# A change to a kernel

A Trainium2 kernel in Tile. Each change is traced through the code before it is run; then its result is given, and at the end why.

## The inputs

From the reference program:

~~~python
D_MODEL = 1024
BATCH = 1
SEQ = 2048
DEPTH = 1
MIX_WIDTH = D_MODEL
HG_HEADS = 4
HG_DK = 128
HG_DV = 128
HG_KEY_WIDTH = HG_HEADS * HG_DK
HG_VAL_WIDTH = HG_HEADS * HG_DV
HG_CHUNK = 64
ATT_HEADS = 8
ATT_KV_HEADS = 2
ATT_GROUP = ATT_HEADS // ATT_KV_HEADS
ATT_HD = 64
ATT_Q_WIDTH = ATT_HEADS * ATT_HD
ATT_KV_WIDTH = ATT_KV_HEADS * ATT_HD
WINDOW = 128
ATT_BLOCK = 128
HG_COLS = 2 * HG_KEY_WIDTH + 2 * HG_VAL_WIDTH
ATT_COLS = ATT_Q_WIDTH + 2 * ATT_KV_WIDTH
IN_COLS = HG_COLS + ATT_COLS
D_FF = 2816
CONV_W = 3
EPS = 1e-6
kernel_name = "hymba_hgrn2_swa_sink_convffn"
_drawn_inputs = setup_inputs
def setup_inputs(seed: int = 0) -> dict:
    key = jax.random.key(seed)
    ks = jax.random.split(key, 16)
    f32 = jnp.float32
    nrm = lambda k, shape, s: jax.random.normal(k, shape, f32) * s
    return {
        "x": jax.random.normal(ks[0], (BATCH, SEQ, D_MODEL), f32),
        "norm_mix_w": 1.0 + nrm(ks[1], (DEPTH, D_MODEL), 0.02),
        "w_in": nrm(ks[2], (DEPTH, D_MODEL, IN_COLS), D_MODEL ** -0.5),
        "b_attn": nrm(ks[3], (DEPTH, ATT_COLS), 0.02),
        "lb_logits": nrm(ks[4], (DEPTH + 1, HG_KEY_WIDTH), 0.1),
        "hg_norm_w": 1.0 + nrm(ks[5], (DEPTH, HG_DV), 0.02),
        "sinks": nrm(ks[6], (DEPTH, ATT_HEADS), 0.5),
        "w_out": nrm(ks[7], (DEPTH, MIX_WIDTH, D_MODEL), MIX_WIDTH ** -0.5),
        "norm_ffn_w": 1.0 + nrm(ks[8], (DEPTH, D_MODEL), 0.02),
        "w_gate": nrm(ks[9], (DEPTH, D_MODEL, D_FF), D_MODEL ** -0.5),
        "w_up": nrm(ks[10], (DEPTH, D_MODEL, D_FF), D_MODEL ** -0.5),
        "conv_w": nrm(ks[11], (DEPTH, CONV_W, D_FF), CONV_W ** -0.5),
        "conv_b": nrm(ks[12], (DEPTH, D_FF), 0.02),
        "w_down": nrm(ks[13], (DEPTH, D_FF, D_MODEL), D_FF ** -0.5),
        "final_norm_w": 1.0 + nrm(ks[14], (D_MODEL,), 0.02),
    }
def setup_inputs(seed=0):
    import zlib
    import numpy as np
    out = dict(_drawn_inputs(seed))
    spreads = {}
    factors = {'norm_mix_w': 2.805,
     'b_attn': 12.252,
     'hg_norm_w': 5.616,
     'sinks': 64.0,
     'norm_ffn_w': 4.266,
     'conv_b': 5.941,
     'final_norm_w': 23.56}
    for name, (base, spread) in spreads.items():
        noise = np.random.default_rng([zlib.crc32(name.encode()), seed]).standard_normal(out[name].shape)
        drawn = base * np.exp(spread * noise) if base else spread * noise
        out[name] = __import__('jax').numpy.asarray(drawn.astype(out[name].dtype))
    for name, factor in factors.items():
        out[name] = (out[name] * factor).astype(out[name].dtype)
    return out
~~~

## The kernel

This version passes the check below. Parts that the changes do not touch are left out, as marked.

~~~python
import math
from contextlib import ExitStack
import concourse.bass as bass
import concourse.tile as tile
from concourse import mybir
from concourse._compat import with_exitstack
F32 = mybir.dt.float32
F32R = mybir.dt.float32r
U32 = mybir.dt.uint32
I32 = mybir.dt.int32
AF = mybir.ActivationFunctionType
ALU = mybir.AluOpType
AX = mybir.AxisListType
PSUM = bass.MemoryType.PSUM
P = 128
D = 1024
KT = D // P
S = 2048
HALF = 1024
NH = S // HALF
TT = HALF // P
NB = HALF // 512
HG = 4
ATT_J = 4
HD = 64
FF = 2816
FT = FF // P
EPS = 1e-6
PIECES = [2, 2, 2, 2, 2, 1]
GA = 1152
OPS = ["B11", "T1", "B21", "T2", "T3", "B22", "T4"]
QUADS = ["A11", "A12", "A21", "A22"]
PRODUCTS = [("P1", "A11", "B11"), ("P5", "S1", "T1"), ("P6", "S2", "T2"), ("P3", "S4", "B22"),
            ("P7", "S3", "T3"), ("P2", "A12", "B21"), ("P4", "A22", "T4")]
AFTER = {2: 'po'}
UP_AFTER = 'T2'
ORDER = ("f0 q0 l0 qa0 v0 s0 f1 p0 sc0 w0 pv0 q1 l1 qa1 pw0 g0 s1 qa2 sc1 w1 m4 f2 pv1 g1 p1 m1 q2 pw1 l2 "
         "sc2 v1 m0 pv2 qa3 s2 p2 pw2 f3 m6 q3 l3 m5 sc3 g2 pv3 pw3 m2 g3 s3 p3").split()
LEVELS = [1, 2, 4, 8, 16, 32, 64]
NEG = -1.0e30
UT = 7
RAW = 3
VB = 2
@with_exitstack
def hymba_layer(ctx: ExitStack, tc: tile.TileContext, a: dict, out: bass.AP, rows_out: bass.AP):
    nc = tc.nc
    def pool(name, bufs=1, space=None, stack=ctx, **kw):
        if space is not None:
            kw["space"] = space
        return stack.enter_context(tc.tile_pool(name=name, bufs=bufs, **kw))
    cp = pool("const")
    xp = pool("x")
    wp = pool("w")
    hp = pool("h")
    sp = pool("small", bufs=2)
    dp = pool("dram", space=bass.MemoryType.DRAM)
    mmp = pool("mm", bufs=4, space=PSUM)
    hgp = pool("hgp", bufs=2, space=PSUM)
    atp = pool("atp", bufs=2, space=PSUM)
    spaces = {"mm": mmp, "hg": hgp, "at": atp}
    def ps(kind, name):
        return spaces[kind].tile([P, 512], F32, tag=kind, name=name)
    aux = ("hg", "at")
    def halves():
        return [(b, slice(b * 512, (b + 1) * 512)) for b in range(NB)]
    nmw = cp.tile([P, 16], F32, name="nmw")[:, 0:KT]
    nc.scalar.dma_start(nmw, a["norm_mix_w"])
    ones = cp.tile([P, P], F32, name="ones")
    nc.vector.memset(ones, 1.0)
    ident = cp.tile([P, P], F32, name="ident")
    state = cp.tile([P, HG, P], F32, name="state")
    warm = cp.tile([P, 32], F32, name="warm")[:, 0:1]
    nc.scalar.activation(warm, ones[:, 0:1], AF.Tanh)
    nc.gpsimd.memset(ident, 1.0)
    nc.gpsimd.affine_select(out=ident, in_=ident, compare_op=ALU.is_equal, fill=0.0,
                            base=0, pattern=[[-1, P]], channel_multiplier=1)
    halo = cp.tile([P, FT, 2], F32, name="halo")
    nc.vector.memset(halo, 0.0)
    kc = cp.tile([P, 2, P], F32R, name="kcarry")
    vc = cp.tile([P, P], F32, name="vcarry")
    class C:
        pass
    marks = {}
    def constants():
        C.own = cp.tile([P, P], F32, name="own")
        C.ownT = cp.tile([P, P], F32, name="ownT")
        C.prevT = cp.tile([P, P], F32, name="prevT")
        for t, op, sgn in ((C.own, ALU.is_ge, 1), (C.ownT, ALU.is_ge, -1), (C.prevT, ALU.is_gt, 1)):
            nc.gpsimd.memset(t, 1.0)
            nc.gpsimd.affine_select(out=t, in_=t, compare_op=op, fill=0.0, base=0,
                                    pattern=[[-sgn, P]], channel_multiplier=sgn)
        C.lmask = {}
        for m in LEVELS[:5]:
            t = cp.tile([P, 2, 64], F32, name=f"lmask{m}")
            nb = 64 // m
            nc.gpsimd.memset(t, 1.0)
            for side in range(2):
                ts = t[:, side]
                nc.gpsimd.affine_select(out=ts, in_=ts, compare_op=ALU.is_ge, fill=0.0, base=-side * m,
                                        pattern=[[-2 * m, nb], [0, m]], channel_multiplier=1)
                nc.gpsimd.affine_select(out=ts, in_=ts, compare_op=ALU.is_ge, fill=0.0, base=m - 1 + side * m,
                                        pattern=[[2 * m, nb], [0, m]], channel_multiplier=-1)
            C.lmask[m] = t
        battn = C.battn = cp.tile([P, 6], F32, name="battn")
        nc.sync.dma_start(battn, a["b_attn"])
        C.bq = cp.tile([P, ATT_J], F32, name="bq")
        nc.vector.tensor_scalar(C.bq, battn[:, 0:ATT_J], 0.125, None, op0=ALU.mult)
        C.hgw = cp.tile([P, 1], F32, name="hgw")
        nc.sync.dma_start(C.hgw, a["hg_norm_w"])
        nc.vector.tensor_scalar(C.hgw, C.hgw, 0.5, None, op0=ALU.mult)
        C.sinkb = cp.tile([P, ATT_J, 2], F32, name="sinkb")
        nc.sync.dma_start(C.sinkb.rearrange("p j k -> p (j k)"), a["sinks"].to_broadcast([P, 8]))
        C.nfw = cp.tile([P, KT], F32, name="nfw")
        nc.sync.dma_start(C.nfw, a["norm_ffn_w"])
        C.fnw = cp.tile([P, KT], F32, name="fnw")
        nc.sync.dma_start(C.fnw, a["final_norm_w"])
        C.cw = cp.tile([P, FT, 4], F32, name="cw")
        nc.sync.dma_start(C.cw, a["conv"])
        lbl = cp.tile([P, 2, HG], F32, name="lbl")
        nc.sync.dma_start(lbl, a["lb_logits"])
        lbm = cp.tile([P, HG], F32, name="lbm")
        nc.vector.tensor_tensor(lbm, lbl[:, 0], lbl[:, 1], op=ALU.max)
        lbe = cp.tile([P, 2, HG], F32, name="lbe")
        nc.vector.tensor_tensor(lbe, lbl, lbm.unsqueeze(1).to_broadcast([P, 2, HG]), op=ALU.subtract)
        nc.scalar.activation(lbe, lbe, AF.Exp)
        nc.vector.tensor_tensor(lbm, lbe[:, 0], lbe[:, 1], op=ALU.add)
        nc.vector.reciprocal(lbm, lbm)
        C.lb = cp.tile([P, HG], F32, name="lb")
        nc.vector.tensor_tensor(C.lb, lbe[:, 0], lbm, op=ALU.mult)
        C.omlb = cp.tile([P, HG], F32, name="omlb")
        nc.vector.tensor_scalar(C.omlb, C.lb, -0.5, 0.5, op0=ALU.mult, op1=ALU.add)
        nc.vector.tensor_scalar(C.lb, C.lb, 0.5, 0.5, op0=ALU.mult, op1=ALU.add)
    made = []
    def sums(dst, acc):
        n = acc.shape[-1] // P
        for c0 in range(0, n, 4):
            k = min(4, n - c0)
            st = ps(aux[c0 // 4 % 2], "pst")
            for c in range(k):
                nc.tensor.transpose(st[:, c * P:(c + 1) * P], acc[:, (c0 + c) * P:(c0 + c + 1) * P], ident)
            nc.vector.tensor_reduce(dst[:, c0:c0 + k], st[:, 0:k * P].rearrange("p (c t) -> p c t", c=k),
                                    axis=AX.X, op=ALU.add)
    def rsqrt(ss, n, scale, keep=None):
        ms = sp.tile([P, n], F32, tag=f"ms{n}", name="ms")
        if keep:
            sums(ms, ss)
            ss = ms
        nc.vector.tensor_scalar(ms, ss, scale, EPS, op0=ALU.mult, op1=ALU.add)
        y = sp.tile([P, n], F32, tag=f"y{n}{keep}", name="y")
        yi = y.bitcast(I32)
        nc.vector.tensor_scalar(yi, ms.bitcast(I32), 1, None, op0=ALU.logical_shift_right)
        nc.vector.tensor_scalar(yi, yi, -1.0, float(0x5F3759DF), op0=ALU.mult, op1=ALU.add)
        nc.vector.tensor_scalar(ms, ms, -0.5, None, op0=ALU.mult)
        t = sp.tile([P, n], F32, tag=f"t{n}", name="t")
        for _ in range(3):
            nc.vector.tensor_tensor(t, y, y, op=ALU.mult)
            nc.vector.tensor_tensor(t, t, ms, op=ALU.mult)
            made.append(nc.vector.scalar_tensor_tensor(y, t, 1.5, y, op0=ALU.add, op1=ALU.mult))
        return y
    def raw4(src):
        t = wp.tile([P, D], F32, tag="raw", name="raw", bufs=RAW)
        if src is not None:
            nc.sync.dma_start(t, src)
        return t
    def prep(src, slots=False, parts=(slice(0, D),)):
        raw = raw4(None)
        hi, lo = [hp.tile([P, D], F32R, tag="m", name=f"w{t}", bufs=KT) if slots else
                  wp.tile([P, D], F32R, tag=t, name=f"w{t}", bufs=2) for t in ("hi", "lo")]
        for c in parts:
            nc.sync.dma_start(raw[:, c], src[:, c])
            nc.scalar.copy(hi[:, c], raw[:, c])
            nc.vector.tensor_tensor(lo[:, c], raw[:, c], hi[:, c].bitcast(F32), op=ALU.subtract)
        return hi, lo
    def unit(src, X, name, order=range(KT), kind="mm", then={}, in_turn=False):
        hi, lo = src if isinstance(src, tuple) else prep(src)
        o = [ps(aux[b] if kind == "aux" else kind, f"{name}{b}") for b in range(NB)]
        order = list(order)
        for both in [[h] for h in halves()] if in_turn else [halves()]:
            for i, kt in enumerate(order):
                if i in then:
                    then[i]()
                wh, wl = hi[:, kt * P:(kt + 1) * P], lo[:, kt * P:(kt + 1) * P]
                xh, xl = X[kt]
                for w, x, f, l in ((wh, xh, kt == order[0], False), (wh, xl, False, False),
                                   (wl, xh, False, kt == order[-1])):
                    for b, bs in both:
                        nc.tensor.matmul(o[b], w, x[:, bs], start=f, stop=l)
        return o
    def new_x():
        return (xp.tile([P, HALF], F32R, tag="xh", name="XH", bufs=KT),
                xp.tile([P, HALF], F32R, tag="xl", name="XL", bufs=KT))
    def split(src, w=None, eng=None, dst=None):
        h, l = dst or new_x()
        if w is None:
            nc.scalar.copy(h, src)
            (eng or nc.vector).tensor_tensor(l, src, h.bitcast(F32), op=ALU.subtract)
        else:
            nc.scalar.activation(h, src, AF.Identity, scale=w)
            nc.vector.scalar_tensor_tensor(l, src, w, h.bitcast(F32), op0=ALU.mult, op1=ALU.subtract)
        return h, l
    class Stats:
        def __init__(self, acc, sq=None, eng=None, k=0):
            self.acc, self.sq, self.eng, self.k = acc, sq, eng or [nc.vector], k
        def halves(self):
            n = self.acc.shape[-1] // 2
            return [Stats(self.acc[:, i * n:(i + 1) * n], self.sq, self.eng, self.k) for i in range(2)]
        def add(self, src):
            t = self.acc if self.k == 0 else self.sq()[:, 0:src.shape[-1]] if self.sq else src
            nc.scalar.activation(t, src, AF.Square)
            if self.k:
                self.eng[self.k % len(self.eng)].tensor_tensor(self.acc, self.acc, t, op=ALU.add)
            self.k += 1
        def inverse(self, keep):
            n = self.acc.shape[-1]
            nt = n // P
            self.rs = rsqrt(self.acc, nt, 1.0 / D, keep)
            return made[-1]
        def spread(self, bank=None):
            n = self.acc.shape[-1]
            w = min(n, 512)
            for b in range(n // w):
                pb = ps(aux[b % 2 if bank is None else bank], "pinv")[:, 0:w]
                for c in range(w // P):
                    i = b * w // P + c
                    nc.tensor.transpose(pb[:, c * P:(c + 1) * P], self.rs[:, i:i + 1].to_broadcast([P, P]), ident)
                if bank is not None:
                    return pb
                nc.scalar.copy(self.acc[:, b * w:(b + 1) * w], pb)
    def inv_tile():
        return xp.tile([P, HALF], F32, tag="inv", name="invb", bufs=1)
    def slot(name):
        return hp.tile([P, HALF], F32, tag="m", name=name, bufs=KT)
    def load(hf, X, stage):
        st = Stats(inv_tile())
        for kt in range(KT):
            x = stage()
            X.append(new_x())
            nc.sync.dma_start(x, a["xP"][kt, :, hf * HALF:(hf + 1) * HALF])
            split(x, nmw[:, kt:kt + 1], dst=X[kt])
            st.add(x)
            yield st
    def load_first(X, W):
# ... lines 243 to 245 left out
        W += [[wp.tile([P, D], F32R, tag=t, name=f"w{t}", bufs=2) for t in ("hi", "lo")] for _ in range(2)]
        def weights(n):
            for u, c0, c1 in todo.pop(n, ()):
                c = slice(c0, c1)
                hi, lo = W[u]
                nc.sync.dma_start(raws[u][:, c], a["w_att"][ATT_J + u][:, c])
                nc.scalar.copy(hi[:, c], raws[u][:, c])
                nc.vector.tensor_tensor(lo[:, c], raws[u][:, c], hi[:, c].bitcast(F32), op=ALU.subtract)
        weights(0)
        for kt in range(KT):
            x = slot("x")
            X.append(new_x())
            for c in [bs for _, bs in halves()] if kt == 0 else [slice(0, HALF)]:
                nc.sync.dma_start(x[:, c], a["xP"][kt, :, c])
                split(x[:, c], nmw[:, kt:kt + 1], dst=[t[:, c] for t in X[kt]])
            weights(kt + 1)
            wait.append(x)
# ... lines 263 to 267 left out
    def first_unit(X, W, i, then={}, kind="mm"):
        return unit(tuple(W[i]) if W else a["w_att"][ATT_J + i], X, "kv", kind=kind, then=then)
    def blocks(t, turn=False):
        v = t.rearrange("p (g r) -> p g r", r=32)
        return v[:, :, ::-1] if turn else v
    def across(t, base, dims):
        v = t[:, :]
        return bass.AP(v.tensor, v.offset + base, [list(v.ap[0])] + dims)
    def rows(kv):
        return slice(kv * HD, (kv + 1) * HD)
    def att_keys(hf, kv, invb, p):
        KS = p.tile([P, 2, P + HALF], F32R, name="KS")
        V = p.tile([P, 1 + TT, P], F32, name="V")
# ... lines 281 to 283 left out
        kT, vT = [p.tile([P, HALF], F32, tag="f", name=n, bufs=2) for n in ("kT", "vT")]
# ... lines 285 to 294 left out
            pv = ps("at", "pv")
# ... lines 296 to 303 left out
    def attend(hf, j, X, invb, KS, V, mix, p):
# ... lines 305 to 312 left out
        for g in range(NB):
            sc = p.tile([P, 2, 4, P], F32, tag="sc", name="sc", bufs=2)
            gs = slice(g * 512, (g + 1) * 512)
            for kv in range(2):
                r, other = rows(kv), rows(1 - kv)
                qh, ql = [p.tile([P, 512], F32R, tag="pp", name=n, bufs=4) for n in ("qh", "ql")]
# ... lines 319 to 322 left out
                for i0 in (0, 2):
                    pb = ps("at", "psc")
                    first = hf == 0 and g == 0 and i0 == 0
                    for i in range(2):
                        n = g * 4 + i0 + i
                        w0 = 1 if first and i == 0 else 0
                        o = pb[:, i * 256 + w0 * P:(i + 1) * 256]
                        ks = slice((n + w0) * P, (n + 2) * P)
                        for t, qx in enumerate((qh, ql)):
                            nc.tensor.matmul(o, qx[:, (i0 + i) * P:(i0 + i + 1) * P], KS[:, kv, ks],
# ... lines 333 to 342 left out
            m = p.tile([P, 2, 4], F32, tag="mx", name="m", bufs=2)
# ... lines 344 to 347 left out
            es = p.tile([P, 2, 4], F32, tag="es", name="es", bufs=2)
            nc.vector.tensor_tensor(es, sk, m, op=ALU.subtract)
            nc.vector.tensor_scalar(m, m, -1.0, None, op0=ALU.mult)
            den = p.tile([P, 2, 4], F32, tag="den", name="den", bufs=2)
# ... lines 352 to 361 left out
        for g, sc in enumerate(scs):
            pm = []
            for kv in range(2):
                pm.append([p.tile([P, 4, P], F32, tag="pp", name=n, bufs=4) for n in ("po", "pp")])
                pt = ps("at", "ppt")
# ... lines 367 to 371 left out
            oT = ps("at", "poT")
# ... lines 373 to 391 left out
    def hgrn(hf, h, X, invb, vs, WG, gates, mix, p, fu=None):
        fu = fu or unit(a["w_f"][h], X, "f")
        f = p.tile([P, HALF], F32, tag="f", name="f", bufs=2)
        for b, bs in halves():
            nc.vector.tensor_tensor(f[:, bs], fu[b], invb[:, bs], op=ALU.mult)
            nc.scalar.activation(f[:, bs], f[:, bs], AF.Tanh, scale=0.5)
        yield
        qu = unit(a["w_q"][h], X, "hq")
        q = slot(f"hg{h}")
        for b, bs in halves():
            nc.vector.scalar_tensor_tensor(q[:, bs], qu[b], 128.0 ** -0.5, invb[:, bs], op0=ALU.mult, op1=ALU.mult)
        nc.vector.tensor_scalar(f, f, C.omlb[:, h:h + 1], C.lb[:, h:h + 1], op0=ALU.mult, op1=ALU.add)
        yield
        K = p.tile([P, HALF], F32, tag="K", name="K", bufs=2)
        nc.vector.tensor_scalar(K, f, -1.0, 1.0, op0=ALU.mult, op1=ALU.add)
        Q = p.tile([P, HALF], F32, tag="Q", name="Q", bufs=2)
        nc.vector.tensor_tensor(Q, q, f, op=ALU.mult)
        ST = p.tile([P, TT, P], F32, tag="t4", name="ST", bufs=2)
        nc.gpsimd.memset(ST[rows(1), :, 0:64], 0.0)
        pd = ps("hg", "pdiag")
        for c in range(TT):
            for k in range(2):
                ts = slice(c * P + k * 64, c * P + (k + 1) * 64)
                nc.tensor.matmul(pd[rows(k), c * 64:(c + 1) * 64], K[:, ts], q[:, ts], start=True, stop=True)
        for k in range(2):
            r = rows(k)
            nc.vector.tensor_tensor(ST[r, :, r], pd[r].rearrange("p (c t) -> p c t", t=64),
                                    ident[r, r].unsqueeze(1).to_broadcast([64, TT, 64]), op=ALU.mult)
        late = ORDER.index(f"p{h}") < ORDER.index(f"g{h}")
        def gate():
            gu = unit(WG.get(h, a["w_g"][h]), X, "g")
            s = p.tile([P, HALF], F32, tag="f", name="sg", bufs=2)
            t = p.tile([P, HALF], F32, tag="f", name="ug", bufs=2) if late else q
            for b, bs in halves():
                nc.vector.tensor_tensor(blocks(t[:, bs], b), blocks(gu[b]), blocks(invb[:, bs]), op=ALU.mult)
                nc.scalar.activation(s[:, bs], t[:, bs], AF.Tanh, scale=0.5)
                if late:
                    nc.vector.tensor_tensor(q[:, bs], q[:, bs], t[:, bs], op=ALU.mult)
                nc.vector.scalar_tensor_tensor(q[:, bs], s[:, bs], 1.0, q[:, bs], op0=ALU.add, op1=ALU.mult)
        gates[h] = gate
        F = f
        for m in LEVELS:
            nb = HALF // (2 * m)
            pl = ps("hg", "plev")
            if m < 32:
                n, nu = 64 // m, TT // 2
                far, near = [[512 - m, 2], [P, nu], [2 * m, n], [1, m]], [[512 + m, 2], [P, nu], [2 * m, n], [1, m]]
                G = p.tile([P, 512], F32, tag="G", name="G", bufs=2)
                nc.scalar.copy(across(G, 0, [[m, 2], [P, nu], [2 * m, n], [1, m]]), across(K, 0, near))
                for u in range(nu):
                    marks[m] = nc.tensor.matmul(across(pl, u * 64, [[256, 2], [1, 64]]), G[:, u * P:(u + 1) * P],
                                                across(Q, u * P + m, [far[0]] + far[2:]), start=True, stop=True)
                nf = P // m
                Kv, Qv = across(K, 0, near), across(Q, m, far)
                Fk = across(F, 1, [[4 * nf - 1, 2], [nf, nu], [2, n], [0, m]])
                Fq = across(F, 0, [[4 * nf + 1, 2], [nf, nu], [2, n], [0, m]])
                nc.vector.tensor_tensor(Kv, Kv, Fk, op=ALU.mult)
                nc.vector.tensor_tensor(Qv, Qv, Fq, op=ALU.mult)
            else:
                Qv = Q.rearrange("p (b w m) -> p b w m", w=2, m=m)
                Kv = K.rearrange("p (b w m) -> p b w m", w=2, m=m)
                for c in range(TT):
                    for s0 in range(0, P, 2 * m):
                        o = pl[s0:s0 + m, c * m:(c + 1) * m] if m < 64 else pl[rows(c % 2), c // 2 * m:(c // 2 + 1) * m]
                        nc.tensor.matmul(o, K[:, c * P + s0:c * P + s0 + m],
                                         Q[:, c * P + s0 + m:c * P + s0 + 2 * m], start=True, stop=True)
                Fv = F.rearrange("p (b w) -> p b w", w=2)
                nc.vector.tensor_tensor(Qv[:, :, 1], Qv[:, :, 1], Fv[:, :, 0:1].to_broadcast([P, nb, m]), op=ALU.mult)
                nc.vector.tensor_tensor(Kv[:, :, 0], Kv[:, :, 0], Fv[:, :, 1:2].to_broadcast([P, nb, m]), op=ALU.mult)
            Fv = F.rearrange("p (b w) -> p b w", w=2)
            Fn = p.tile([P, max(nb, 16)], F32, tag=f"F{m}", name=f"F{m}", bufs=1)[:, 0:nb]
            nc.vector.tensor_tensor(Fn, Fv[:, :, 0], Fv[:, :, 1], op=ALU.mult)
            F = Fn
            if m < 32:
                mk = C.lmask[m].bitcast(U32).rearrange("p s t -> p (s t)")
                nc.vector.copy_predicated(across(ST.rearrange("p c t -> p (c t)"), m, far),
                                          across(mk, 0, [[64, 2], [0, nu], [m, n], [1, m]]),
                                          pl.rearrange("p (s u b m) -> p s u b m", s=2, u=nu, m=m))
                continue
            if m == 64:
                for k in range(2):
                    nc.scalar.copy(ST[0:m].rearrange("p (c k) t -> p c k t", k=2)[:, :, k, m:],
                                   pl[rows(k), 0:TT // 2 * m].rearrange("p (c m) -> p c m", m=m))
                continue
            for s0 in range(0, P, 2 * m):
                nc.scalar.copy(ST[s0:s0 + m, :, s0 + m:s0 + 2 * m],
                               pl[s0:s0 + m, 0:TT * m].rearrange("p (c m) -> p c m", c=TT))
        yield
        v = vs[h]
        kept = TT if hf + 1 < NH else TT - 1
        Kn = p.tile([P, TT, P], F32, tag="t4", name="Kn", bufs=2)
        for b in range(NB):
            pk = ps("hg", "pkn")
            n = min(4, kept - 4 * b)
            for i in range(n):
                c = slice((b * 4 + i) * P, (b * 4 + i + 1) * P)
                nc.tensor.transpose(pk[:, i * P:(i + 1) * P], K[:, c], ident)
            nc.scalar.copy(Kn[:, 4 * b:4 * b + n].rearrange("p a b -> p (a b)"), pk[:, 0:n * P])
        SS = p.tile([P, TT, P], F32, tag="SS", name="SS", bufs=1)
        for b in range(NB):
            pu = ps("hg", "pu")
            for c in range(4 * b, min(4 * b + 4, kept)):
                i = c % 4
                marks["pu"] = nc.tensor.matmul(pu[:, i * P:(i + 1) * P], Kn[:, c], v[:, c], start=True, stop=True)
            for c in range(4 * b, min(4 * b + 4, kept)):
                i = c % 4
                if hf == 0 and c == 0:
                    nc.vector.tensor_copy(SS[:, 0], pu[:, 0:P])
                    continue
                prev = state[:, h] if c == 0 else SS[:, c - 1]
                nc.vector.scalar_tensor_tensor(SS[:, c], prev, F[:, c:c + 1], pu[:, i * P:(i + 1) * P],
                                               op0=ALU.mult, op1=ALU.add)
        yield
        g = q
        on = p.tile([P, TT, P], F32, tag="t4", name="on", bufs=2)
        ss = p.tile([P, TT], F32, tag="ss", name="ss", bufs=2)
        po = [ps("hg", "po") for _ in range(NB)]
        for c in range(TT):
            cs = slice(c * P, (c + 1) * P)
            prev = state[:, h] if c == 0 else SS[:, c - 1]
            o = po[c // 4][:, c % 4 * P:(c % 4 + 1) * P]
            empty = hf == 0 and c == 0
            marks["po"] = nc.tensor.matmul(o, ST[:, c], v[:, c], start=True, stop=empty)
            if not empty:
                marks["po"] = nc.tensor.matmul(o, Q[:, cs], prev, start=False, stop=True)
            nc.scalar.activation(on[:, c], o, AF.Square, accum_out=ss[:, c:c + 1])
        rs = rsqrt(ss, TT, 1.0 / P)
        if h == HG - 1:
            mix[h] = new_x()
        else:
            mix[h] = g
        for b, bs in halves():
            nc.vector.tensor_tensor(on[:, 4 * b:4 * b + 4], po[b].rearrange("p (i t) -> p i t", i=4),
                                    rs[:, 4 * b:4 * b + 4].unsqueeze(2).to_broadcast([P, 4, P]), op=ALU.mult)
        for b, bs in halves():
            pt = ps("hg", "pot")
            for i in range(4):
                nc.tensor.transpose(pt[:, i * P:(i + 1) * P], on[:, 4 * b + i], ident)
            if late:
                nc.scalar.activation(blocks(q[:, bs]), blocks(pt, b), AF.Identity, scale=C.hgw)
            else:
                nc.vector.scalar_tensor_tensor(blocks(g[:, bs]), blocks(pt, b), C.hgw, blocks(g[:, bs]),
                                               op0=ALU.mult, op1=ALU.mult)
            if h == HG - 1:
                hi, lo = mix[h]
                nc.scalar.copy(hi[:, bs], g[:, bs])
                nc.vector.tensor_tensor(lo[:, bs], g[:, bs], hi[:, bs].bitcast(F32), op=ALU.subtract)
        if hf + 1 < NH:
            nc.vector.tensor_copy(state[:, h], SS[:, TT - 1])
        yield
    def project_v(hf, pr, X, rs, p):
        v = [p.tile([P, TT, P], F32, tag="v", name="v", bufs=VB) for _ in range(2)]
        parts = [prep(a["w_v"][pr, s]) for s in range(2)]
        for tt in range(TT):
            o = ps("mm", "pvv")
            t = slice(tt * P, (tt + 1) * P)
            for kt in range(KT):
                hi, lo = parts[kt // 4]
                xh, xl = X[kt]
                c = slice((kt % 4) * 256, (kt % 4 + 1) * 256)
                nc.tensor.matmul(o[:, 0:256], xh[:, t], hi[:, c], start=kt == 0, stop=False)
                nc.tensor.matmul(o[:, 0:256], xl[:, t], hi[:, c], start=False, stop=False)
                nc.tensor.matmul(o[:, 0:256], xh[:, t], lo[:, c], start=False, stop=kt == KT - 1)
            for i in range(2):
                nc.scalar.activation(v[i][:, tt], o[:, i * P:(i + 1) * P], AF.Identity, scale=rs[:, tt:tt + 1])
        return v
    def split_into(h, l, src, eng=None):
        nc.scalar.copy(h, src)
        return (eng or nc.vector).tensor_tensor(l, src, h.bitcast(F32), op=ALU.subtract)
    class Operands:
        def __init__(self, p):
            self.p, self.t = p, {}
        def get(self, op, i):
            if (op, i // 2) not in self.t:
                if op in ("B11", "T1", "B21"):
                    pl, tags, n = self.p, ("xh2", "xl2"), 6
                else:
                    pl, tags, n = xp, ("xh", "xl"), KT
                self.t[op, i // 2] = [pl.tile([P, 2, 512], F32R, tag=t, name=op, bufs=n) for t in tags]
            h, l = self.t[op, i // 2]
            return h[:, i % 2], l[:, i % 2]
    def out_proj(hf, M, p):
        order = [0, 4, 1, 5, 2, 6, 7, 3]
        lo, hi = slice(0, 512), slice(512, HALF)
        acc = inv_tile()
        st = Stats(acc)
        sts = [Stats(acc[:, bs], lambda: p.tile([P, 512], F32, tag="ut", name="sq", bufs=UT)) for _, bs in halves()]
        ops = Operands(p)
        ops.get("B11", 0)
        kept, v = [], []
        W = [prep(a["w_out"][d], d == 2) for d in range(3)]
        first = None
        for d in range(KT):
            t = slot(f"h{d}")
            nc.sync.dma_start(t, a["xT"][d, :, hf * HALF:(hf + 1) * HALF])
            if d == KT - 2:
                W += [prep(a["w_out"][k]) for k in (d, d + 1)]
                first = prep_pair(a["w_gate"][0], a["w_gate"][1],
                                  lambda n, shape=[P, D]: p.tile(shape, F32R, tag="dd" if n == "dd" else "ga", name=n,
                                                                 bufs=1 if n == "dd" else 2),
                                  lambda n: p.tile([P, 512], F32, tag="ut", name=n, bufs=UT))
            if d >= len(W):
                W.append(prep(a["w_out"][d]))
            with tc.issue_after(marks[AFTER[d]].ins) if d in AFTER else ExitStack():
                o = unit(W[d], M, "pop", order, "at" if d == 2 else "mm", in_turn=d == KT - 1)
            if d < 2:
                W.append(prep(a["w_out"][3 + d]))
            k = dp.tile([P, HALF], F32, name=f"keep{hf}{d}")
            kept.append(k)
            u = v[d - 4] if d >= 4 else None
            w = [t[:, bs] if d < KT - 1 else p.tile([P, 512], F32, tag="ut", name="v7", bufs=UT) for _, bs in halves()]
            for b, bs in halves():
                nc.vector.tensor_tensor(t[:, bs], t[:, bs], o[b], op=ALU.add)
                sts[b].add(t[:, bs])
                nc.sync.dma_start(k[:, bs], t[:, bs])
                nc.scalar.activation(w[b], t[:, bs], AF.Identity, scale=C.nfw[:, d:d + 1])
                if d >= 4 and b == 0:
                    split_into(*ops.get("B21", d - 4), w[0])
            v.append(t)
            if d < 4:
                split_into(*ops.get("B11", d), t[:, lo])
                t1 = p.tile([P, 512], F32, tag="ut", name="t1", bufs=UT)
                nc.vector.tensor_tensor(t1, t[:, hi], t[:, lo], op=ALU.subtract)
                split_into(*ops.get("T1", d), t1)
                continue
            nc.vector.tensor_tensor(u[:, hi], w[1], u[:, hi], op=ALU.subtract)
            nc.vector.tensor_tensor(u[:, lo], u[:, hi], u[:, lo], op=ALU.add)
            nc.vector.tensor_tensor(w[0], w[0], u[:, lo], op=ALU.subtract)
        for op, base, part in (("T2", 0, lo), ("T3", 0, hi), ("B22", 4, hi), ("T4", 4, lo)):
            for i in range(4):
                marks[op] = split_into(*ops.get(op, i),
                                       w[op == "B22"] if base + i == KT - 1 else v[base + i][:, part])
        return kept, ops, st, first
    def prep_pair(src1, src2, home=None, ut=None, raws=None):
        r1, r2 = raws or (raw4(src1), raw4(src2))
        lo, hi = slice(0, 512), slice(512, D)
        def ring():
            return (wp.tile([P, D], F32R, tag="hi", name="whi", bufs=2),
                    wp.tile([P, D], F32R, tag="lo", name="wlo", bufs=2))
        def m(name, shape=[P, D], dt=F32R):
            return hp.tile(shape, dt, tag="m", name=name, bufs=KT)
        A = None if home else ring()
        if A:
            split_into(*A, r1)
        if home:
            S1, S2, S4 = [ut(n) for n in ("S1", "S2", "S4")]
        else:
            S = m("S", [P, D], F32)
            S1, S2, S4 = S[:, lo], S[:, hi], r1[:, hi]
        B = Sh, Sl = [(home or m)(n) for n in ("Sh", "Sl")]
        nc.vector.tensor_tensor(S1, r2[:, lo], r2[:, hi], op=ALU.add)
        nc.vector.tensor_tensor(S2, S1, r1[:, lo], op=ALU.subtract)
        nc.vector.tensor_tensor(r2[:, lo], r1[:, lo], r2[:, lo], op=ALU.subtract)
        nc.vector.tensor_tensor(S4, r1[:, hi], S2, op=ALU.subtract)
        if home:
            split_into(Sh[:, hi], Sl[:, hi], S2)
            split_into(Sh[:, lo], Sl[:, lo], S1)
        else:
            split_into(Sh, Sl, S)
        if not A:
            A = ring()
            split_into(*A, r1)
        R = ring()
        split_into(*R, r2)
        dd = (home or m)("dd" if home else "S4", [P, 2, 512])
        split_into(dd[:, 0], dd[:, 1], S4)
        cut = lambda t, c: (t[0][:, c], t[1][:, c])
        return {"A11": cut(A, lo), "A12": cut(A, hi), "S1": cut(B, lo), "S2": cut(B, hi),
                "S3": cut(R, lo), "A22": cut(R, hi), "S4": (dd[:, 0], dd[:, 1])}
    def pair_unit(W, ops, p, evac, then={}, ahead=False):
        def prod(o, w, t, more=False):
            wh, wl = W[w]
            then.pop(w, lambda: None)()
            for i in range(4):
                xh, xl = ops.get(t, i)
                ws = slice(i * P, (i + 1) * P)
                nc.tensor.matmul(o, wh[:, ws], xh, start=i == 0 and not more, stop=False, skip_group_check=more)
                nc.tensor.matmul(o, wh[:, ws], xl, start=False, stop=False, skip_group_check=more)
                nc.tensor.matmul(o, wl[:, ws], xh, start=False, stop=i == 3, skip_group_check=more)
        def out(o, name):
            t = p.tile([P, 512], F32, tag="ut", name=name, bufs=UT)
            nc.scalar.copy(t, o)
            return t
        X = ps("mm", "X")
        prod(X, "A11", "B11")
        s1 = out(X, "s1")
        Y = ps("hg", "Y")
        if ahead:
            prod(Y, "S1", "T1")
        Z = ps("at", "Z")
        prod(Z, "A12", "B21")
        evac(0, 0, Z, s1)
        prod(X, "S2", "T2", True)
        u2 = out(X, "u2")
        if not ahead:
            prod(Y, "S1", "T1")
        s5 = out(Y, "s5")
        prod(X, "S3", "T3", True)
        u3 = out(X, "u3")
        evac(1, 1, u3, s5)
        prod(Y, "S4", "B22", True)
        evac(0, 1, Y, u2)
        prod(X, "A22", "T4", True)
        evac(1, 0, X, None)
    def gate_up(hf, ops, hs, nxt, p):
        acts = {op: [dp.tile([P, n, 512], F32, name=f"act{hf}{op}{i}") for i, n in enumerate(PIECES)] for op in OPS}
        lo, hi = slice(0, 512), slice(512, HALF)
        invb = hs.acc
        srcs = [w[2 * pr:2 * pr + 2] for pr in range(FT // 2) for w in (a["w_gate"], a["w_up"])]
        for pr in range(FT // 2):
            f0 = 2 * pr
            W, nxt = nxt, None
            ga = [p.tile([P, GA], F32, tag="ga", name="ga", bufs=2)[:, 0:2 + HALF] for _ in range(2)]
            def gate(i, j, x, y):
                dst = ga[i][:, 2 + j * 512:2 + (j + 1) * 512]
                iv = invb[:, j * 512:(j + 1) * 512]
                if y is not None:
                    nc.vector.tensor_tensor(dst, x, y, op=ALU.add)
                    x = dst
                later.append(lambda: nc.vector.tensor_tensor(dst, x, iv, op=ALU.mult))
                if pr:
                    flush()
            def flush():
                while later:
                    later.pop(0)()
            later = []
            then = {"S3": lambda: hs.inverse("h"), "A22": lambda: (hs.spread(), flush())} if pr == 0 else {}
            raws = [raw4(srcs[2 * pr + 1][i]) for i in range(2)]
            with ExitStack() if pr else tc.issue_after(marks[UP_AFTER].ins):
                nxt = prep_pair(None, None, raws=raws)
            pair_unit(W, ops, p, gate, then, pr == 0)
            flush()
            ys = []
            for i in range(2):
                ft, g = f0 + i, ga[i]
                nc.scalar.copy(g[:, 0:2], halo[:, ft])
                nc.scalar.copy(halo[:, ft], g[:, HALF:HALF + 2])
                y = slot("y")
                nc.scalar.activation(y, g[:, 2:2 + HALF], AF.Identity, scale=C.cw[:, ft, 2:3], bias=C.cw[:, ft, 3:4])
                for w in (1, 0):
                    nc.vector.scalar_tensor_tensor(y, g[:, w:w + HALF], C.cw[:, ft, w:w + 1], y,
                                                   op0=ALU.mult, op1=ALU.add)
                nc.scalar.activation(y, y, AF.Silu)
                nc.vector.tensor_tensor(y, y, invb, op=ALU.mult)
                ys.append(y)
            def up(i, j, x, y):
                dst = ys[i][:, j * 512:(j + 1) * 512]
                if y is not None:
                    nc.vector.tensor_tensor(y, x, y, op=ALU.add)
                    x = y
                nc.vector.tensor_tensor(dst, x, dst, op=ALU.mult)
            W = nxt
            if pr + 1 < FT // 2:
                nxt = prep_pair(srcs[2 * pr + 2][0], srcs[2 * pr + 2][1])
            pair_unit(W, ops, p, up)
            y1, y2 = ys
            dst = {op: acts[op][pr // 2][:, pr % 2] for op in OPS}
            tt = slot("T13")
            nc.sync.dma_start(dst["B11"], y1[:, lo])
            nc.sync.dma_start(dst["B21"], y2[:, lo])
            nc.sync.dma_start(dst["B22"], y2[:, hi])
            nc.vector.tensor_tensor(tt[:, lo], y1[:, hi], y1[:, lo], op=ALU.subtract)
            nc.sync.dma_start(dst["T1"], tt[:, lo])
# ... lines 755 to 761 left out
    def down(hf, kept, acts, p):
        lo, hi = slice(0, 512), slice(512, HALF)
        final = hf + 1 == NH
        NP = len(PIECES)
        todo = [(name, w, t, j) for name, w, t in PRODUCTS for j in range(NP)]
        S = {}
        def w_raw(q, j, home=(p, "xl2", 6)):
            pl, tag, n = home
            t = pl.tile([P, PIECES[j], 512], F32, tag=tag, name="wr", bufs=n)
            nc.sync.dma_start(t, a["w_down"][QUADS.index(q), :, 2 * j:2 * j + PIECES[j]])
            return t
        def w_op(w, j):
            if w == "S1":
                r1, r2 = w_raw("A21", j), w_raw("A22", j)
                t = S[j] = p.tile([P, PIECES[j], 512], F32, tag="xh2", name="S", bufs=6)
# ... lines 777 to 789 left out
        def prep_piece(k):
            name, w, op, j = todo[k]
            raw = wp.tile([P, PIECES[j], 512], F32, tag="raw", name="raw", bufs=RAW)
# ... lines 793 to 802 left out
            for t, (pl, tags, n) in zip((raw, src), homes):
                h, l = [pl.tile([P, PIECES[j], 512], F32R, tag=g, name=g + "d", bufs=n) for g in tags]
# ... lines 805 to 808 left out
        def load_h():
            for d in range(KT):
                t = slot(f"h{d}")
                nc.sync.dma_start(t, kept[d])
                hh.append(t)
        def weigh(d, bs):
            t = hh[d][:, bs]
            nc.scalar.activation(t, t, AF.Identity, scale=C.fnw[:, d:d + 1])
        def add(t, o):
            nc.vector.tensor_tensor(t, t, o, op=ALU.add)
        def done(st, d, bs):
            st.add(hh[d][:, bs])
            weigh(d, bs)
        def product(k, o, d, cols=slice(0, 512)):
            name, _, _, j = todo[k]
            (ah, al), (wh, wl) = ready[k]
            more = name not in ("P1", "P2", "P5")
            n = PIECES[j]
            c = slice(d * P, (d + 1) * P)
            for i in range(n):
                f, l = j == 0 and i == 0 and not more, j + 1 == NP and i + 1 == n
                nc.tensor.matmul(o, wh[:, i, c], ah[:, i, cols], start=f, stop=False, skip_group_check=more)
                nc.tensor.matmul(o, wh[:, i, c], al[:, i, cols], start=False, stop=False, skip_group_check=more)
                nc.tensor.matmul(o, wl[:, i, c], ah[:, i, cols], start=False, stop=l, skip_group_check=more)
        ready = {k: prep_piece(k) for k in range(2)}
        load_h()
        if final:
            fw = p.tile([P, 512], F32, name="fw")
# ... lines 837 to 839 left out
        for k, (name, _, _, j) in enumerate(todo):
            if k + 2 < len(todo):
                ready[k + 2] = prep_piece(k + 2)
            if j == 0:
# ... lines 844 to 849 left out
                if name == "P3":
                    acc = inv_tile() if final else wp.tile([P, HALF], F32, tag="raw", name="sums", bufs=RAW)
                    s1, s2 = [Stats(acc[:, bs], lambda: p.tile([P, 512], F32, tag="ut", name="fsq", bufs=UT))
                              for bs in (lo, hi)]
                if name == "P2" and not final:
                    stage = iter(("xh2", "xl2") * (KT // 2))
                    loading = load(hf + 1, X, lambda: p.tile([P, HALF], F32, tag=next(stage), name="x", bufs=6))
# ... lines 857 to 860 left out
            if k == end + 1:
                s2.inverse("o2")
            elif k == end + 3:
                s2.spread()
                finish(hf, hh, s2, hi, nc.sync)
            for d in range(4):
                product(k, o[d], d)
            if j + 1 < NP:
                continue
            for d in range(4):
# ... lines 871 to 881 left out
                if name == "P3":
                    done(s2, d, hi)
                elif name == "P7":
                    done(s2, d + 4, hi)
                elif name == "P2":
                    done(s1, d, lo)
                elif name == "P4":
                    done(s1, d + 4, lo)
        if final:
            for k in range(end + 3, len(todo)):
                ready[k] = prep_piece(k)
            last_rows(hf, hh, s1, fw, ready, range(end, len(todo)), p,
                      {(0, 1): lambda: s2.inverse("o2"),
                       (0, 3): lambda: (s2.spread(), finish(hf, hh, s2, hi, nc.sync))})
            return None
        kv = [first_unit(X, None, 0, {3: lambda: s1.inverse("o"), 7: lambda: xs.inverse("x")}, "aux")]
        kv.append(first_unit(X, None, 1, {2: lambda: (s1.spread(), finish(hf, hh, s1, lo, nc.sync)), 4: xs.spread}))
        f0 = unit(a["w_f"][0], X, "f")
        return X, kv, xs.acc, xs.rs, f0
    def last_rows(hf, hh, st, fw, ready, pieces, p, then):
        base = None
        def ut(name, n=512):
            return p.tile([P, n], F32, tag="ut", name=name, bufs=UT)
        def small(name):
            return sp.tile([P, 1], F32, tag=name, name=name)
        for tb in range(4):
# ... lines 908 to 912 left out
            for n, k in enumerate(pieces):
                then.pop((tb, n), lambda: None)()
                if (tb, n) == (0, 4):
                    base = sp.tile([P, 4], F32, tag="base", name="base")
                    sums(base, st.acc)
                    nc.vector.tensor_scalar(base, base, 1.0 / D, EPS, op0=ALU.mult, op1=ALU.add)
                    half = sp.tile([P, 4], F32, tag="half", name="half")
                    nc.vector.tensor_scalar(half, base, -0.5, None, op0=ALU.mult)
                if (tb, n) == (0, 5):
                    o1 = ps("at", "rows1")
# ... lines 923 to 950 left out
            def spread(tb=tb, ts=ts, y=y):
                inv = ps("at", "pinv")
                nc.tensor.transpose(inv[:, 0:P], y.to_broadcast([P, P]), ident)
                for d in range(4):
                    h = hh[d][:, ts]
                    nc.vector.tensor_tensor(h, h, inv[:, 0:P], op=ALU.mult)
                    nc.sync.dma_start(out[d, :, hf * HALF + tb * P:hf * HALF + (tb + 1) * P], h)
            then[(tb + 1, 3)] = spread
    def finish(hf, hh, st, bs, eng, inv=None):
        for d in range(KT):
            t = hh[d][:, bs]
            nc.vector.tensor_tensor(t, t, st.acc if inv is None else inv, op=ALU.mult)
            eng.dma_start(out[d, :, hf * HALF + bs.start:hf * HALF + bs.stop], t)
    X, W = [], []
# ... lines 965 to 967 left out
    xs.inverse("x")
    f0 = unit(a["w_f"][0], X, "f", kind="aux", then={4: xs.spread})
    nxt = X, kv, xs.acc, xs.rs, f0
    for hf in range(NH):
        X, kv, invb, rs, f0 = nxt
        with ExitStack() as st:
            p = pool(f"mix{hf}", stack=st, reuse_waits="tile")
            KS, V = att_keys(hf, kv, invb, p)
            mix = [None] * KT
            vs = []
            M, WG, gates = {}, {}, {}
            heads = [hgrn(hf, h, X, invb, vs, WG, gates, mix, p, None if h else f0) for h in range(HG)]
            pairs = [attend(hf, h, X, invb, KS, V, mix, p) for h in range(HG)]
            for name in ORDER:
                stage, n = name[:-1], int(name[-1])
                if stage in ("f", "q", "l", "s", "p"):
# ... lines 984 to 992 left out
                else:
                    M[n] = split(mix[n])
            M[7], M[3] = mix[7], mix[3]
        with ExitStack() as st:
# ... lines 997 to 1002 left out
    def cols(w, idx):
        t = w[:, idx].reshape(KT, P, len(idx))
        return t.transpose(1, 0, 2).reshape(P, -1)
# ... lines 1006 to 1041 left out
def kernel(**inputs):
# ... lines 1043 to 1047 left out
    aps = {k[3:]: nc.dram_tensor(k, v.shape, mybir.dt.from_np(v.dtype), kind="ExternalInput").ap()
           for k, v in arrays.items()}
    out = nc.dram_tensor("out", (KT, P, S), F32, kind="ExternalOutput").ap()
    rows = nc.dram_tensor("rows", (5, P, 512), F32, kind="ExternalOutput").ap()
# ... lines 1052 to 1061 left out
~~~

## The check

Each version is built for the chip and then run in the instruction-level simulator with its race detector on. The run must end, and the outputs must be finite and agree with the reference within bounds. A version can fail by a data race, a semaphore race, a deadlock, NaN or inf, wrong values, a read of memory that it has not written, or a refusal by the build. The simulator fills memory that was never written with NaN and refuses most reads of bytes that still belong to an earlier tile. Tile gives a tile its slot at its first write; tiles of one tag take their slots in the order in which the code first writes them, while other ready work may be reordered; a deadlock over slots is found when the kernel is built.

## Change 1, to the kernel above

~~~diff
--- before.py
+++ after.py
@@ -34,8 +34,8 @@
             ("P7", "S3", "T3"), ("P2", "A12", "B21"), ("P4", "A22", "T4")]
 AFTER = {2: 'po'}
 UP_AFTER = 'T2'
-ORDER = ("f0 q0 l0 qa0 v0 s0 f1 p0 sc0 w0 pv0 q1 l1 qa1 pw0 g0 s1 qa2 sc1 w1 m4 f2 pv1 g1 p1 m1 q2 pw1 l2 "
-         "sc2 v1 m0 pv2 qa3 s2 p2 pw2 f3 m6 q3 l3 m5 sc3 g2 pv3 pw3 m2 g3 s3 p3").split()
+ORDER = ("f0 q0 l0 qa0 v0 s0 f1 p0 sc0 w0 pv0 q1 l1 qa1 pw0 g0 s1 qa2 sc1 m4 f2 pv1 p1 q2 pw1 l2 f3 sc2 v1 m0 "
+         "q3 pv2 s2 l3 p2 pw2 qa3 m5 m6 sc3 g1 m1 g2 m2 pv3 pw3 g3 s3 p3").split()
 LEVELS = [1, 2, 4, 8, 16, 32, 64]
 NEG = -1.0e30
 UT = 7
@@ -571,7 +571,7 @@
             h, l = self.t[op, i // 2]
             return h[:, i % 2], l[:, i % 2]
     def out_proj(hf, M, p):
-        order = [0, 4, 1, 5, 2, 6, 7, 3]
+        order = [0, 4, 5, 6, 1, 2, 7, 3]
         lo, hi = slice(0, 512), slice(512, HALF)
         acc = inv_tile()
         st = Stats(acc)
~~~

### Trace

1. The diff, hunk by hunk.
   - `ORDER`: drops `w1`; moves `f3`, `q3` and `l3` earlier, so that `s2 l3 p2` replaces `s2 p2 pw2 f3 m6 q3 l3`; moves `qa3` and `m5` to later places; puts `g1 m1` after `p1` and near `g2 m2`. It touches the rings `f`, `K`, `Q`, `t4`, `SS`, `m` (`hg{h}`), the PSUM kinds, and `late`.
   - `order` in `out_proj`: `[0, 4, 5, 6, 1, 2, 7, 3]`. This is the contraction order only.

2. Is `order` still a full permutation with correct flags? It holds 0 to 7 once each. `start` follows `kt == order[0]`, which is 0, and `stop` follows `order[-1]`, which is 3. Both ends are unchanged. The accumulation group opens once per bank, so the Trainium skill's PSUM rule, that a group's first matmul clears the bits, is kept.

3. Does anything need `w1`? Line `gu = unit(WG.get(h, a["w_g"][h]), X, "g")` falls back to the DRAM source, and `unit` then calls `prep(src)`. The dispatch that fills `WG` is left out, but the fallback covers an absent entry. This one is harmless.

4. `late` for each head. p0 precedes g0, so it is true. p1 now precedes g1, so it turns from false to true. p2 precedes g2, true. g3 precedes p3, false. With h=1 late, `p1` writes q with `scale=C.hgw` and the gate later multiplies q by `t` and by `s + 1`. `m1` follows `g1`, so it reads the finished product. The arithmetic agrees with the other branch.

5. Tag `f`, two slots. First writes after `kT, vT`: f0, f1, g0's pair, f2, f3, g1's pair, g2's pair, g3's `sg`. An `f` is last read at level m=1 (`F = f`, then `F = Fn`), so l2 frees f2 and l3 frees f3 before g1 needs both slots. No cycle arises here.

6. `K` and `Q`, two slots each, and `SS`, one. K2 lives to s2 and Q2 to p2; K3 and Q3 take the second slots in l3. SS2 is written in s2 and SS3 only in s3, after p2. These fit.

7. Tag `t4`, `bufs=2`: `ST` is written in stage l and read until stage p, `Kn` lives inside s, and `on` is written in p. First writes in the new order: ST0, Kn0, on0, ST1, Kn1, on1, ST2, Kn2, ST3, on2, then Kn3 and on3. For heads 0 and 1 the sequence l, s, p leaves at most ST plus one more, so two slots suffice. In the middle: l2 puts ST2 in slot A, s2 puts Kn2 in slot B, and Kn2 is released after the `pu` matmuls. Then l3's `nc.gpsimd.memset(ST[rows(1), :, 0:64], 0.0)` takes B for ST3. Next p2 needs a slot for on2 while A holds ST2 and B holds ST3.

8. Can either slot come free? ST3 is read by `nc.tensor.matmul(o, ST[:, c], v[:, c], ...)` in p3, and p3's own predecessor s3 writes Kn3, which comes after on2 in the same tag. So B stays taken until after on2. A is freed only after the last of p2's eight matmuls that read `ST[:, c]`.

9. Could those eight matmuls run before on2 is written, so that A frees in time? The loop at c=0 issues the matmuls into `po[0]` columns 0:128, then `nc.scalar.activation(on[:, c], o, AF.Square, accum_out=ss[:, c:c + 1])`, which is on2's first write. At c=1 the matmul writes `po[0]` columns 128:256, the same bank. Tile serialises two engines on one bank of a tensor, and the Trainium skill's PSUM page says why: two engines on one bank and quadrant collide even at disjoint columns. So matmul c=1 waits for the Square of c=0, that Square waits for slot A, and slot A waits for the matmuls c=1, 2 and 3.

10. Does reordering escape it? Only ST3 being first written after on2 would, and first writes of a tag follow code order. The former sequence had p2 before l3, so on2 took Kn2's slot; the ring was never asked for ST2, ST3 and on2 together. Whether `attend` or `att_keys` use `t4` on left-out lines cannot be seen; another user would only add pressure.

11. Remaining places. `m5`, `m6`, `m1` and `m2` call `split`, whose `new_x` slots wait on X either way; all come after their `pw` or `g` stage as far as the printed names show. The `pw` bodies are left out.

12. Weighing: `out_proj`'s order, the missing `w1` and the changed `late` all close. The `t4` ring does not: three tiles of 4096 bytes per partition must live in two slots, and the wait closes on itself on every schedule, already with hf=0. The forecast is a slot deadlock found while the kernel is built.

Verdict before the run: it deadlocks (chance of passing: 5 in 100).

### Result

The version deadlocked.

~~~text
DeadlockException: Deadlock detected!
Tile on_2866 (needed by I-2871, InstActivation from kernel.py::517) is waiting for a slot of tag 't4' of pool 'mix0' (bufs=2); all of that tag's slots are held by ST_2081, ST_2747.
Tile h4_3847 (needed by I-3848, InstDMACopy from kernel.py::586) is waiting for a slot of tag 'm' of pool 'h' (bufs=8); all of that tag's slots are held by h0_3549, h1_3624, h2_3701, h3_3776, hg2_2037, hg3_2673, whi_3544, wlo_3545.
Tile whi_3602 (needed by I-3605, InstTensorCopy from kernel.py::171) is waiting for a slot of tag 'hi' of pool 'w' (bufs=2); all of that tag's slots are held by whi_3532, whi_3538.
Tile sg_3421 (needed by I-3423, InstActivation from kernel.py::427) is waiting for a slot of tag 'f' of pool 'mix0' (bufs=2); all of that tag's slots are held by sg_3277, ug_3278.
Tile raw_3997 (needed by I-4000, InstDMACopy from kernel.py::170) is waiting for a slot of tag 'raw' (without tag= or offset=, a tile's tag is its name) of pool 'w' (bufs=3); all of that tag's slots are held by raw_3601, raw_3676, raw_3921.
If the tiles on a line above must be live at the same time, raise bufs= for their tag or give some of them another tag.
  line 1052, in kernel: with tile.TileContext(nc, schedule_with_timeline_sim=True) as tc:
~~~

## Trying a fix

Steps 7 to 10 found this: on_2866 of p2 waits for a `t4` slot (bufs=2) while ST_2081 of l2 and ST_2747 of l3 hold both. The other four tiles wait downstream of it. Placing `l3` directly after `p2` restores on2's slot and keeps the other moves.

~~~diff
--- before.py
+++ after.py
@@ -36,5 +36,5 @@
 UP_AFTER = 'T2'
 ORDER = ("f0 q0 l0 qa0 v0 s0 f1 p0 sc0 w0 pv0 q1 l1 qa1 pw0 g0 s1 qa2 sc1 m4 f2 pv1 p1 q2 pw1 l2 f3 sc2 v1 m0 "
-         "q3 pv2 s2 l3 p2 pw2 qa3 m5 m6 sc3 g1 m1 g2 m2 pv3 pw3 g3 s3 p3").split()
+         "q3 pv2 s2 p2 l3 pw2 qa3 m5 m6 sc3 g1 m1 g2 m2 pv3 pw3 g3 s3 p3").split()
 LEVELS = [1, 2, 4, 8, 16, 32, 64]
 NEG = -1.0e30
~~~

Kn2 releases its slot to on2 while ST2 holds the other; ST3 follows once either is released. The `f`, `K`, `Q` and `v` rings keep two live tiles at most, and `l3` still precedes `g1`. No tile grows, so the space total stays. The remaining risk is a second fault in the left-out attention lines or the `m` and `xh` rings, which looks small. Chance of passing: 86 in 100.

The patched version passed the check.

The pass confirms the slot order and that the other waits were downstream. It does not show how many tiles the `f`, `K`, `Q` and `v` rings hold at once, and the patched version was not run on a chip. The patch cures the fault for the check; it gives up only the change's placing of `l3` before `p2`, and so that overlap of heads 2 and 3. No other printed place needs mending.

## Why change 1 failed

The deciding rule is Tile's: a slot is released only after all of its tile's accessors, and the tiles of one tag take slots in the order in which the code first writes them. The kernel before the change was protected by having `p2` before `l3`: `on` of head 2 followed `Kn`, and `ST` of head 3 came after both, when head 2's readers no longer depended on it.

On a chip. The build stops while the instructions are being ordered, so no program exists and nothing reaches a chip.

The trace in hindsight. Steps 7 to 9 decided it: the ring order, the two `ST` tiles in both slots, and the matmul-to-Square wait. The message does not name that last wait; it follows from the shared bank. Recounted, the `t4` order and 8 × 128 × 4 = 4096 bytes per partition hold. Step 9's "slot A waits for the matmuls c=1, 2 and 3" counts short: head 2's `ST` is read at `c` = 1 to 7, seven more; the cycle stands. Step 1 is wrong that `m5` moves to a later place: no stage that followed `m5` before the change now precedes it, and `g1`, `m1` and `m6`, which preceded it, now follow it; the verdict does not rest on this. No run shows whether left-out lines use `t4`, the doubt of step 10, but the only holders at the deadlock are the two `ST` tiles. The patched version keeps the dropped `w1`, the changed `late` and the new `order`, so the conclusions of steps 2 to 4 stand in the simulator. Step 3 and step 11 leaned on left-out dispatch and `pw` bodies, and said so.

To carry over. When stages of software-pipelined heads are reordered, list each shared tag's first writes in the new order and check that, at each one, fewer than `bufs` earlier tiles have accesses that cannot run before it. An access that the code places later, but that waits for nothing behind that write, can still be moved ahead of it and free the slot.
